# A change to a kernel

A Trainium2 kernel in Tile for eight cores. Each change is traced through the code before it is run; then its result is given, and at the end why.

## The inputs

From the reference program:

~~~python
D_MODEL = 1024
BATCH = 1
SEQ = 1024
DEPTH = 1
N_MLSTM_HEADS = 4
MLSTM_WIDTH = D_MODEL // 2
V_HEAD_DIM = MLSTM_WIDTH // N_MLSTM_HEADS
QK_HEAD_DIM = V_HEAD_DIM // 2
QK_WIDTH = N_MLSTM_HEADS * QK_HEAD_DIM
N_GATES = 4 * N_MLSTM_HEADS
CHUNK = 128
N_FOURIER_GROUPS = 4
FOURIER_WIDTH = D_MODEL - MLSTM_WIDTH
FOURIER_GROUP_DIM = FOURIER_WIDTH // N_FOURIER_GROUPS
MIX_WIDTH = MLSTM_WIDTH + FOURIER_WIDTH
IN_SPLITS = [QK_WIDTH, QK_WIDTH, MLSTM_WIDTH, MLSTM_WIDTH, FOURIER_WIDTH, N_GATES]
IN_COLS = sum(IN_SPLITS)
D_FF = 4 * D_MODEL
N_MOD = 6
ALPHA = (2 * DEPTH) ** 0.25
BETA = (8 * DEPTH) ** -0.25
LN_EPS = 1e-5
kernel_name = "hybrid_mlstm_fnet_deepnorm_adaln_block"
_first_inputs = setup_float32
_narrow_inputs = setup_float32
~~~

The reference program's inputs, by name, type and shape, before any split over the cores:

~~~text
x: bfloat16 [1, 1024, 1024]
c: bfloat16 [1, 1024]
w_ada: bfloat16 [1, 1024, 6144]
b_ada: bfloat16 [1, 6144]
w_in: bfloat16 [1, 1024, 2064]
b_gate: bfloat16 [1, 16]
mlstm_norm_w: bfloat16 [1, 512]
w_out: bfloat16 [1, 1024, 1024]
ln1_g: bfloat16 [1, 1024]
ln1_b: bfloat16 [1, 1024]
w_ff1: bfloat16 [1, 1024, 4096]
b_ff1: bfloat16 [1, 4096]
w_ff2: bfloat16 [1, 4096, 1024]
b_ff2: bfloat16 [1, 1024]
ln2_g: bfloat16 [1, 1024]
ln2_b: bfloat16 [1, 1024]
~~~

## The kernel

This version passes the check below. Parts that the changes do not touch are left out, as marked.

~~~python
import numpy as np
import ml_dtypes
import concourse.bass as bass
import concourse.tile as tile
from concourse import mybir
from concourse.libnrt import PhysicalAddress, get_dma_mask_from_physical, logical_to_physical_core_id
from concourse.kernels.custom_comms.operand import DstId, remote_transfer
F32 = mybir.dt.float32
BF = mybir.dt.bfloat16
ALU = mybir.AluOpType
ACT = mybir.ActivationFunctionType
AX = mybir.AxisListType
ALPHA = 2 ** 0.25
EPS = 1e-5
GROUP = [list(range(8))]
SHARE = {"fo": "P", "fq": "Sw", "rr": "wps", "x1p": "wp", "yy": "wp", "rx": "ln1_t", "h2": "xn", "x1": "qS", "tF": "ab", "pmf": "ab", "pmb": "wv", "tf": "ax"}
def input_shard_spec():
    all8 = ("core_a", "core_b", "hbm")
    return {
        "x": (None, all8, None),
        "w_ff1": (None, None, "hbm"),
        "b_ff1": (None, "hbm"),
        "w_ff2": (None, "hbm", None),
    }
# ... lines 25 to 37 left out
def _peer(phys):
    return phys ^ 1
def _send(cc, arm, dst_phys, src, dst, sem):
    pa = PhysicalAddress.from_phys(dst_phys)
    mask = get_dma_mask_from_physical(arm.pa.phys, dst_phys)
    cc.remote_dma_fused([remote_transfer(
        dst_ids=[DstId(rid=pa.rid, pnc=pa.pnc)], dma_engine_mask=mask,
        remote_sem=sem.sem, src=src, dst=dst)])
    return bin(mask).count("1")
def _swap(tc, cc, src, dst, sem):
    n = 0
    for arm in tc.SwitchCoreId([mybir.EngineType.Pool], n=256):
        n = _send(cc, arm, _peer(arm.pa.phys), src, dst, sem)
    trig = cc.last_trigger
    cc.wait_inc(sem, n, acquire=[dst])
    return trig
def _join(tc, cc, pairs, sem):
    n = 0
    for arm in tc.SwitchCoreId([mybir.EngineType.Pool], n=256):
        h = arm.logical % 2
        n = 0
        for src, dst in pairs:
            for phys in (_peer(arm.pa.phys), arm.pa.phys):
                n += _send(cc, arm, phys, src, dst(h), sem)
    cc.wait_inc(sem, n, acquire=[dst(h) for _, dst in pairs for h in (0, 1)])
def kernel(tc, ins, outs):
    nc = tc.nc
    V, S, G, T = nc.vector, nc.scalar, nc.gpsimd, nc.tensor
# ... lines 66 to 89 left out
    def after(later, earlier):
        tc.add_manual_dep(later.ins, earlier.ins.name, mybir.DependencyInfo(
            mybir.DependencyClass.Sync, mybir.DependencyReason.DATA), reason="order")
    with tc.tile_pool(name="sb", bufs=1) as sb, \
            tc.tile_pool(name="ps", bufs=8, space=bass.MemoryType.PSUM) as pp, \
            tc.manual_schedule(engines={mybir.EngineType.PE, mybir.EngineType.DVE, mybir.EngineType.Activation}):
        def bank(shape=(128, 512), dt=F32):
            return pp.tile(list(shape), dt, name="bank", tag="b")
        def st(shape, dt, name):
            return sb.tile(list(shape), dt, name=name, tag=SHARE.get(name, name))
# ... lines 100 to 106 left out
        w2t = st([128, 16, 1024], BF, "w2t")
# ... lines 108 to 168 left out
        G.tensor_copy(out=selE[0:64, :, 0:64], in_=idt[0:64, 384:392].unsqueeze(2).broadcast_to([64, 8, 64]))
        G.tensor_copy(out=selE[64:128, :, 64:128], in_=idt[64:128, 392:400].unsqueeze(2).broadcast_to([64, 8, 64]))
        def warm(n):
            wb = bank()
            for _ in range(n):
                T.matmul(wb[:], lhsT=wz[:, 0:128], rhs=wz[:], start=True, stop=True)
        def ln_stats(src, name):
            stt = st([128, 2, 6], F32, name + "_st")
            mv = st([128, 2], F32, name + "_mv")
            rs = st([128, 1], F32, name + "_rs")
            V.bn_stats(out=stt[:, 0], in_=src[:, 0:512])
            V.bn_stats(out=stt[:, 1], in_=src[:, 512:1024])
            V.bn_aggr(out=mv[:], in_=stt[:])
            S.activation(out=rs[:], in_=mv[:, 1:2], func=ACT.Ln, bias=epst[:])
            S.activation(out=rs[:], in_=rs[:], func=ACT.Exp, scale=-0.5)
            return mv, rs
        ce = st([128, 8], F32, "ce")
        S.activation(out=ce[:], in_=cvec[:], func=ACT.Exp, scale=-1.0)
        mv, rs = ln_stats(xs, "lnx")
        V.tensor_scalar(out=ce[:], in0=ce[:], scalar1=1.0, scalar2=None, op0=ALU.add)
        V.reciprocal(out=ce[:], in_=ce[:])
        cact = st([128, 8], BF, "cact")
        V.tensor_tensor(out=cact[:], in0=ce[:], in1=cvec[:], op=ALU.mult)
        xn = st([128, 1024], BF, "xn")
        V.tensor_scalar(out=xn[:], in0=xs[:], scalar1=mv[:, 0:1], scalar2=rs[:], op0=ALU.subtract, op1=ALU.mult)
        def gemv(w, b, n, pm, ms):
            for m in ms:
                for k in range(8):
                    T.matmul(pm[:, m:m + 1], lhsT=w[:, k, m * 128:(m + 1) * 128], rhs=cact[:, k:k + 1], start=(k == 0), stop=False)
                T.matmul(pm[:, m:m + 1], lhsT=b[0:1, m * 128:(m + 1) * 128], rhs=one1[:, 0:1], start=False, stop=True)
        hown = st([128, 8, 128], BF, "hown")
        warm(2)
        cf = st([128, 5, 128], F32, "cf")
        V.tensor_copy(out=cf[:, 0:3], in_=idt[:, 0:384].rearrange("p (a b) -> p a b", a=3))
        bigm = st([128, 2, 128], BF, "bigm")
        V.tensor_scalar(out=bigm[:], in0=cf[:, 1:3], scalar1=-30000.0, scalar2=30000.0, op0=ALU.mult, op1=ALU.add)
        for hf in range(2):
# ... lines 206 to 209 left out
            if hf == 0:
                S.copy(out=hown[:, 0:4], in_=pt[:])
            else:
                V.tensor_copy(out=hown[:, 4:8], in_=pt[:])
        pm1 = bank((128, 2))
        gemv(wadaA, badaA, 2, pm1, (0, 1))
        modm = st([128, 2], F32, "modm")
        V.tensor_copy(out=modm[:], in_=pm1[:])
        V.memset(cf[:, 3], 1.0)
        V.tensor_copy(out=cf[:, 4], in_=idt[:, 127::-1])
        idf, triF, triB, ones, flip = [cf[:, i, :] for i in range(5)]
        negm = st([64, 16], F32, "negm")
        V.tensor_copy(out=negm[:], in_=idt[0:64, 400:416])
        selM = st([128, 2, 8], F32, "selM")
        G.tensor_copy(out=selM[:, 0], in_=selE[:, :, 0])
        G.tensor_copy(out=selM[:, 1], in_=selE[:, :, 64])
        def mask(d):
            Mb = bank((128, 4, 128))
            T.matmul(Mb[:], lhsT=idb, rhs=bigm[:, d, :].unsqueeze(1).broadcast_to([128, 4, 128]), start=True, stop=False, skip_group_check=True)
            return Mb
        masks = {(0, 0): mask(0), (1, 1): mask(1)}
        warm(3)
        hall = [w1t[:, i, :].rearrange("p (b c) -> p b c", c=256) for i in range(4)]
        gall = st([128, 8, 16], F32, "gall")
# ... lines 234 to 236 left out
        def scale_wp(k):
            V.tensor_scalar(out=wps[:, k], in0=wp[:, k], scalar1=sc1[:, k:k + 1], scalar2=None, op0=ALU.mult)
        with tc.collective(replica_groups=GROUP, shared_outs=[h_[:] for h_ in hall] + [modA[:], gall[:]], sems=6) as cc:
            def send_h(i):
                return cc.remote_dma_broadcast_einops(hall[i][:], hown[:, 2 * i:2 * i + 2].rearrange("p k s -> p (k s)"), remote_sem=cc.sems[2 + i], repeat="R p f -> S p R f")
            i0 = cc.remote_dma_broadcast_einops(modA[:], modm[:], remote_sem=cc.sems[0], repeat="R p f -> S p R f")
            ih = [send_h(0), send_h(1)]
            cc.wait_inc(cc.sems[0], i0, acquire=[modA[:]])
            mA = modA[:].rearrange("p r m -> p (r m)")
            V.tensor_scalar(out=sc1[:], in0=mA[:, 8:16], scalar1=1.0, scalar2=None, op0=ALU.add)
            w16s = st([128, 8, 16], BF, "w16s")
            V.tensor_tensor(out=w16s[:], in0=w16[:], in1=sc1[:].unsqueeze(2).broadcast_to([128, 8, 16]), op=ALU.mult)
            V.tensor_copy(out=shb[:], in_=mA[:, 0:8])
            pg = bank((128, 16))
            for k in range(8):
                T.matmul(pg[:], lhsT=shb[:, k:k + 1].broadcast_to([128, 128]), rhs=w16[:, k, :], start=(k == 0), stop=False)
            for k in range(8):
                T.matmul(pg[:], lhsT=hown[:, k, :], rhs=w16s[:, k, :], start=False, stop=(k == 7))
            pb = bank((128, 128))
            for k in range(8):
# ... lines 257 to 266 left out
            scale_wp(1)
            V.tensor_tensor(out=gown[:], in0=pg[:], in1=bg16[:], op=ALU.add)
            for k in range(2, 8):
                scale_wp(k)
# ... lines 271 to 286 left out
        def proj(k, what="qv"):
            hv = hall[k // 2][:].rearrange("p r (k s) -> p r k s", k=2)
            if "q" in what:
                T.matmul(qk[:], lhsT=wps[:, k, 128:256], rhs=hv[:, bass.ds(halfp * 4, 4), k % 2, :], start=(k == 0), stop=(k == 7))
            if "v" in what:
                for b in range(8):
                    T.matmul(vz[b // 4][:, b % 4, :], lhsT=hv[:, b, k % 2, :], rhs=wps[:, k, 0:128], start=(k == 0 and b % 4 == 0), stop=(k == 7), skip_group_check=True)
# ... lines 294 to 296 left out
        V.tensor_copy(out=gates[:].rearrange("p d g (c o) -> p c (d g) o", o=1),
                      in_=gall[:].rearrange("p c (g h) -> p c g h", h=4)[:, :, :, bass.ds(headv, 1)])
# ... lines 299 to 301 left out
        V.scalar_tensor_tensor(out=af[:], in0=fgate, scalar=-1.0, in1=fgate, op0=ALU.mult, op1=ALU.max)
        S.activation(out=af[:], in_=af[:], func=ACT.Exp, scale=-1.0)
        S.activation(out=af[:], in_=af[:], func=ACT.Ln, bias=1.0)
        lf = st([128, 2, 8], F32, "lf")
        V.scalar_tensor_tensor(out=lf[:], in0=fgate, scalar=0.0, in1=af[:], op0=ALU.min, op1=ALU.subtract)
        onesv = cf[:, 3, 0:7]
        V.tensor_tensor_scan(out=px[:, 0, 1:8], data0=onesv, data1=lf[:, 0, 0:7], initial=0.0, op0=ALU.mult, op1=ALU.add)
        V.tensor_tensor_scan(out=px[:, 1, 6::-1], data0=onesv, data1=lf[:, 1, 7:0:-1], initial=0.0, op0=ALU.mult, op1=ALU.add)
# ... lines 310 to 315 left out
        V.tensor_copy(out=Fs[:], in_=Fp[:])
        a4 = a2[:, 0:144].rearrange("p (d x) -> p d x", x=72)[:, :, 0:64].rearrange("p d (b e) -> p d b e", e=32)[:, :, :, 0:8]
        V.tensor_tensor(out=a4, in0=igate.unsqueeze(2).broadcast_to([128, 2, 2, 8]), in1=Fs[:].unsqueeze(2).broadcast_to([128, 2, 2, 8]), op=ALU.subtract)
        At = bank((64, 128))
        T.matmul(At[:], lhsT=a2[:, 0:64], rhs=idf, start=True, stop=False)
# ... lines 321 to 325 left out
        ko = st([64, 512], BF, "ko")
        S.activation(out=ko[:], in_=qk[64:128, :], func=ACT.Identity, bias=bqk[64:128, 0:1])
        S.activation(out=qo[:], in_=qk[0:64, :], func=ACT.Identity, bias=bqk[0:64, 1:2], scale=0.125)
        Ml = st([64, 128], F32, "Ml")
        V.tensor_tensor_scan(out=Ml[:], data0=At[:], data1=zer[:], initial=0.0, op0=ALU.max, op1=ALU.max)
        dg = st([16, 16], F32, "dg")
        V.tensor_scalar(out=dg[:], in0=idf[0:16, 0:16], scalar1=Ml[0:16, 127:128], scalar2=None, op0=ALU.mult)
        Xp = bank((64, 16))
        T.matmul(Xp[:], lhsT=ones[0:16, 0:64], rhs=dg[:], start=True, stop=True)
        V.tensor_tensor(out=xm[:, 0:16], in0=Xp[:], in1=negm[:], op=ALU.add)
        pmx = st([64, 1], F32, "pmx")
        V.tensor_reduce(out=pmx[:], in_=xm[:], axis=AX.X, op=ALU.max)
        dgp = st([16, 16], F32, "dgp")
        V.tensor_scalar(out=dgp[:], in0=idf[0:16, 0:16], scalar1=pmx[0:16], scalar2=None, op0=ALU.mult)
        Md = st([64, 128], F32, "Md")
        DD = st([128, 128], BF, "DD")
        V.tensor_scalar(out=Md[:], in0=Ml[:], scalar1=pmx[:], scalar2=pmx[:], op0=ALU.max, op1=ALU.subtract)
        V.tensor_copy(out=DD[0:64], in_=Md[:])
        V.tensor_tensor(out=DD[32:64], in0=Md[32:64], in1=DD[32:64], op=ALU.subtract)
        V.tensor_copy(out=DD[64:128], in_=DD[0:64, ::-1])
        proj(3, "v")
# ... lines 347 to 349 left out
        exb = st([128, 2, 8], F32, "exb")
        V.tensor_tensor(out=exb[:], in0=a4[:, :, 0, :], in1=pmb[:].rearrange("p (d c) -> p d c", d=2), op=ALU.subtract)
        proj(5, "v")
        qT = st([128, 1024], BF, "qT")
# ... lines 354 to 358 left out
        S.copy(out=Atc[:], in_=At[:])
        nA = st([64, 128], F32, "nA")
        LA = st([128, 128], BF, "LA")
        qev = S.activation(out=nA[:], in_=Atc[:], func=ACT.Identity, bias=pmx[:], scale=-1.0)
        S.activation(out=LA[0:64], in_=Atc[:], func=ACT.Identity, bias=pmx[:], scale=-1.0)
        for d_ in (
                nc.sync.dma_start(out=dft[:], in_=d_t[:, :].rearrange("p (a b c) -> p a b c", a=4, b=2)),
                nc.sync.dma_start(out=cdw[:], in_=d_cd[:, :].rearrange("p (a b c) -> p a b c", a=2, b=2)),
                nc.sync.dma_start(out=wo[:, 4:8], in_=win_k[:, 4:8, 1024:1536])):
            after(d_, qev)
        V.tensor_scalar(out=Mx[0:32], in0=Ml[0:32], scalar1=pmx[0:32], scalar2=None, op0=ALU.max)
        dg2 = st([16, 2, 16], F32, "dg2")
        V.tensor_scalar(out=dg2[:, 0], in0=idf[0:16, 0:16], scalar1=Mx[0:16, 127:128], scalar2=None, op0=ALU.mult)
        V.tensor_scalar(out=dg2[:, 1], in0=idf[0:16, 0:16], scalar1=Md[0:16, 127:128], scalar2=-1.0, op0=ALU.mult, op1=ALU.mult)
        V.tensor_copy(out=Mx[64:96], in_=Mx[0:32, ::-1])
        P = st([128, 2, 8, 128], BF, "P")
        eS = st([128, 1024], BF, "eS")
        qS = st([128, 1024], BF, "qS")
        def build_P(hf, d, full=False):
            Mb = masks.pop((hf, d)) if (hf, d) in masks else mask(d)
            if full:
                T.matmul(Mb[:], lhsT=LA[:], rhs=selE[:, 4 * hf:4 * hf + 4, 64 * d:64 * d + 1].broadcast_to([128, 4, 128]), start=False, stop=False, skip_group_check=True)
            for q in range(4):
                T.matmul(Mb[:, q, :], lhsT=selE[:, 4 * hf + q, 64 * d:64 * d + 1].broadcast_to([128, 128]), rhs=DD[:], start=False, stop=(q == 3), skip_group_check=True)
            if full:
                S.activation(out=P[:, d, 4 * hf:4 * hf + 4], in_=Mb[:], func=ACT.Exp, scale=-1.0)
            else:
                for q in range(4):
                    S.activation(out=P[:, d, 4 * hf + q], in_=Mb[:, q], func=ACT.Exp, scale=-1.0, bias=exb[:, d, 4 * hf + q:4 * hf + q + 1])
        def build_eS(hf):
            eb = bank((128, 4, 128))
            for q in range(4):
                T.matmul(eb[:, q, :], lhsT=selE[:, 4 * hf + q, :], rhs=DD[:], start=True, stop=True)
            S.activation(out=eS[:, 512 * hf:512 * hf + 512], in_=eb[:].rearrange("p a b -> p (a b)"), func=ACT.Exp, scale=-1.0)
        proj(6, "v")
        build_P(0, 0)
        V.tensor_tensor(out=LA[32:64], in0=nA[32:64], in1=LA[32:64], op=ALU.subtract)
        V.tensor_copy(out=LA[64:128], in_=LA[0:64, ::-1])
        xp = bank((128, 3, 16))
# ... lines 398 to 400 left out
        ex = st([128, 3, 16], F32, "ex")
        V.tensor_tensor(out=ex[:, 0].rearrange("p (d c) -> p d c", d=2), in0=a4[:, :, 0, :], in1=xp[:, 0, :].rearrange("p (d c) -> p d c", d=2), op=ALU.subtract)
        V.tensor_copy(out=ex[:, 1], in_=xp[:, 1])
        V.scalar_tensor_tensor(out=ex[:, 2], in0=Fs[:].rearrange("p d c -> p (d c)"), scalar=-1.0, in1=xp[:, 2], op0=ALU.mult, op1=ALU.subtract)
        S.activation(out=ex[:], in_=ex[:], func=ACT.Exp)
        exs = ex[:].rearrange("p w (d c) -> p w d c", d=2)
        build_P(1, 1)
        zp = st([128, 2, 4, 64], BF, "zp")
        for g in range(2):
            sl = slice(4 * g, 4 * g + 4)
            V.tensor_tensor(out=vaug[:, sl, 0:64], in0=vz[g][:, :, 0:64], in1=browB[:].unsqueeze(1).broadcast_to([128, 4, 64]), op=ALU.add)
        zs = st([128, 8, 64], BF, "zs")
# ... lines 413 to 416 left out
        G.tensor_tensor(out=zp[:, 0], in0=zs[:, 0:4], in1=zs[:, 4:8], op=ALU.add)
        G.tensor_tensor(out=zp[:, 1], in0=zs[:, 0:4], in1=zs[:, 4:8], op=ALU.subtract)
        ax = st([128, 1024], F32, "ax")
        with tc.collective(replica_groups=GROUP, shared_outs=[abr[:], hr[:], modG[:]], sems=3) as cc:
# ... lines 421 to 431 left out
            for hf in range(2):
                sp = bank((128, 4, 128))
                for q in range(4):
                    cs = slice((4 * hf + q) * 128, (4 * hf + q) * 128 + 128)
                    T.matmul(sp[:, q, :], lhsT=kT[:, cs], rhs=qT[0:64, cs], start=True, stop=True)
                S.copy(out=Ssb[:, 4 * hf:4 * hf + 4], in_=sp[:])
# ... lines 438 to 455 left out
            for k in range(4):
                for i, o in enumerate((Es, Os)):
                    T.matmul(o, lhsT=zp[:, i, k, :], rhs=dft[:, k, i, :], start=(k == 0), stop=(k == 3))
            def v4(ap):
                return ap.rearrange("p (r t) -> p r t", t=64)
            S.copy(out=ab[:, 0:4, 0, 0, :], in_=v4(Es[:, 0:256]))
            S.copy(out=ab[:, 4:8, 0, 0, :], in_=v4(Es[:, 256:0:-1]))
            S.activation(out=ab[:, 0, 0, 0, 0:1], in_=Es[:, 0:1], func=ACT.Identity, bias=bqk[0:64, 2:3])
            modb = st([128, 16], BF, "modb")
            cc.wait_inc(cc.sems[2], i3, acquire=[modG[:]])
# ... lines 466 to 471 left out
            C = st([128, 7, 65], F32, "C")
# ... lines 473 to 476 left out
            def mod_row(n0):
                gbs = []
                for hf in range(2):
                    gb = bank((128, 4, 128))
                    for q in range(4):
                        n = n0 + 4 * hf + q
                        T.matmul(gb[:, q, :], lhsT=modb[:, n:n + 1].broadcast_to([128, 128]), rhs=idb, start=True, stop=True)
                    gbs.append(gb)
                return gbs
            def mod_out(dst, gbs):
                for hf, gb in enumerate(gbs):
                    S.activation(out=dst[:, 512 * hf:512 * hf + 512], in_=gb[:].rearrange("p a b -> p (a b)"), func=ACT.Identity, bias=1.0)
            def weigh(hf, d, eng):
                eng.tensor_tensor(out=Sw[:, d, 4 * hf:4 * hf + 4], in0=Ssb[:, 4 * hf:4 * hf + 4], in1=P[:, d, 4 * hf:4 * hf + 4], op=ALU.mult)
            weigh(0, 0, V)
            c0 = V.tensor_copy(out=C[:, 0], in_=kv[:, 0])
            after(G.tensor_scalar(out=ax[:], in0=xs[:], scalar1=ALPHA, scalar2=None, op0=ALU.mult), c0)
            for d_ in (
                    nc.sync.dma_start(out=wout[:, 4:8], in_=wos[:, 4:8]),
# ... lines 496 to 510 left out
            def gate_o(op_, ks_):
                for k in ks_:
                    T.matmul(op_[:], lhsT=hmo[:, k, :], rhs=wo[:, k, :], start=(k == 0), stop=(k == 7))
# ... lines 514 to 516 left out
            def num(pairs):
                nb = [bank((128, 4, 65)) for _ in pairs]
                for q in range(4):
                    for (hf, d), b_ in zip(pairs, nb):
                        ch = 4 * hf + q
                        T.matmul(b_[:, q, :], lhsT=Sw[:, d, ch, :], rhs=vaug[:, ch, :], start=True, stop=(ch == 7 * d))
                    for (hf, d), b_ in zip(pairs, nb):
                        ch = 4 * hf + q
                        j = (ch - 1) if d == 0 else (6 - ch)
                        if j >= 0:
                            T.matmul(b_[:, q, :], lhsT=qS[64 * d:64 * d + 64, ch * 128:ch * 128 + 128], rhs=Cb[64 * d:64 * d + 64, j, :], start=False, stop=True)
                return nb
            def div(nm):
                for hf in range(2):
                    sl = slice(4 * hf, 4 * hf + 4)
                    for d in range(2):
                        dp = nm[hf, d][:, :, 64:65]
                        V.scalar_tensor_tensor(out=den[:, sl, d:d + 1], in0=dp, scalar=-1.0, in1=flv[:, sl, d:d + 1], op0=ALU.mult, op1=ALU.max)
                for hf in range(2):
                    sl = slice(4 * hf, 4 * hf + 4)
                    for d in range(2):
                        V.tensor_tensor(out=den[:, sl, d:d + 1], in0=nm[hf, d][:, :, 64:65], in1=den[:, sl, d:d + 1], op=ALU.max)
                V.reciprocal(out=den[:], in_=den[:])
                for hf in range(2):
                    sl = slice(4 * hf, 4 * hf + 4)
                    for d in range(2):
                        V.tensor_tensor(out=hd[:, sl, d], in0=nm[hf, d][:, :, 0:64], in1=den[:, sl, d].unsqueeze(2).broadcast_to([128, 4, 64]), op=ALU.mult)
                return V.tensor_tensor(out=hs_[:], in0=hd[:, :, 0], in1=hd[:, :, 1], op=ALU.add)
            def scale_wout(k, eng):
                return eng.tensor_tensor(out=wout[:, k], in0=wout[:, k], in1=g1b[:], op=ALU.mult)
            i1 = cc.remote_dma_broadcast_einops(abr[:], ab[:].rearrange("p r a w t -> p r (a w t)"), remote_sem=cc.sems[0], rearrange="R P S F -> S P R F")
            trig_ab = cc.last_trigger
# ... lines 549 to 560 left out
            eg = st([128, 512], F32, "eg")
            S.activation(out=eg[:], in_=op_[:], func=ACT.Exp, scale=-1.0)
            hs_done = div(nm)
            cc.wait_inc(cc.sems[0], i1, acquire=[abr[:]])
            i2 = cc.remote_dma_broadcast_einops(hr[:], hs_[:], remote_sem=cc.sems[1], rearrange="R P S F -> S P R F")
            trig_h = cc.last_trigger
            k0 = scale_wout(0, V)
            V.tensor_scalar(out=eg[:], in0=eg[:], scalar1=1e18, scalar2=None, op0=ALU.min)
            scale_wout(1, V)
            for k in (3, 2):
# ... lines 571 to 580 left out
        def load_w1(i, dep):
            after(nc.sync.dma_start(out=w1t[:, :, 512 * i:512 * i + 512], in_=w1s[:, :, 512 * i:512 * i + 512]), dep)
# ... lines 583 to 591 left out
        S.copy(out=yT[:, 4:8], in_=fp[:].rearrange("p g t w -> p g (t w)"))
        sg = st([128, 512], BF, "sg")
        S.activation(out=eg[:], in_=eg[:], func=ACT.Ln, bias=1.0)
        S.activation(out=sg[:], in_=eg[:], func=ACT.Exp, scale=-1.0)
        mf = [bank(), bank()]
        for k in range(4, 8):
            for hf in range(2):
                T.matmul(mf[hf][:], lhsT=yT[:, k, :], rhs=wout[:, k, 512 * hf:512 * hf + 512], start=(k == 4), stop=(k == 7))
        tF = st([128, 1024], F32, "tF")
        def fourier(hf):
            hs = slice(512 * hf, 512 * hf + 512)
            V.tensor_tensor(out=tF[:, hs], in0=mf[hf][:], in1=g1b[:, hs], op=ALU.mult)
        hrv = hr[:].rearrange("p (h j) e -> p h (j e)", j=2)
        hst = st([128, 4, 6], F32, "hst")
        hmv = st([128, 4, 2], F32, "hmv")
        hrs = st([128, 4], F32, "hrs")
        yn = st([128, 4, 128], BF, "yn")
        for h in range(4):
            V.bn_stats(out=hst[:, h], in_=hrv[:, h])
        for h in range(4):
            V.bn_aggr(out=hmv[:, h], in_=hst[:, h])
        S.activation(out=hrs[:].unsqueeze(2), in_=hmv[:, :, 1:2], func=ACT.Ln, bias=epst[:])
        S.activation(out=hrs[:], in_=hrs[:], func=ACT.Exp, scale=-0.5)
        gate = st([128, 512], BF, "gate")
        V.tensor_tensor(out=gate[:], in0=sg[:], in1=rows["mlstm_norm_w"][:], op=ALU.mult)
        hnb = st([128, 4], F32, "hnb")
        V.scalar_tensor_tensor(out=hnb[:].unsqueeze(2), in0=hmv[:, :, 0:1], scalar=-1.0, in1=hrs[:].unsqueeze(2), op0=ALU.mult, op1=ALU.mult)
        for h in range(4):
            if h < 2:
                V.tensor_scalar(out=yn[:, h], in0=hrv[:, h], scalar1=hmv[:, h, 0:1], scalar2=hrs[:, h:h + 1], op0=ALU.subtract, op1=ALU.mult)
            else:
                S.activation(out=yn[:, h], in_=hrv[:, h], func=ACT.Identity, scale=hrs[:, h:h + 1], bias=hnb[:, h:h + 1])
        fourier(0)
        V.tensor_tensor(out=yn[:], in0=yn[:], in1=gate[:].rearrange("p (h e) -> p h e", h=4), op=ALU.mult)
        warm(4)
        yp = bank((128, 4, 128), BF)
        for h in range(4):
            T.transpose(yp[:, h, :], yn[:, h, :], idb)
        fourier(1)
        XP = [slice(0, 384), slice(384, 768), slice(768, 1024)]
        for p in XP:
            G.tensor_tensor(out=ax[:, p], in0=ax[:, p], in1=tF[:, p], op=ALU.add)
        V.tensor_copy(out=yT[:, 0:4], in_=yp[:])
        mx = [bank(), bank(), bank()]
        x1p = st([128, 1024], F32, "x1p")
        def stat_tiles(name):
            return st([128, 3], F32, name + "_s"), st([128, 2], F32, name + "_q"), st([128, 6], F32, name + "_c")
        junk = st([128, 640], BF, "junk")
        def squares(src, bias, out_):
            S.activation(out=junk[:, 0:src.shape[1]], in_=src, func=ACT.Square, bias=bias, accum_out=out_)
        def rsqrt(c, q_):
            S.activation(out=c[:, 5:6], in_=q_, func=ACT.Ln, scale=1.0 / 1024, bias=c[:, 4:5])
            S.activation(out=c[:, 5:6], in_=c[:, 5:6], func=ACT.Exp, scale=-0.5)
        def minus_mean(c, s_):
            V.tensor_scalar(out=c[:, 1:2], in0=c[:, 3:4], scalar1=s_[:, 2:3], scalar2=-1.0 / 1024, op0=ALU.add, op1=ALU.mult)
        as_, aq, ac = stat_tiles("sa")
        bs_, bq, bc = stat_tiles("sc")
        ah, bh = st([128, 1], F32, "sa_h"), st([128, 1], F32, "sc_h")
        for i, p in enumerate(XP):
            w = p.stop - p.start
            for k in (0, 1, 3, 2):
                T.matmul(mx[i][:, 0:w], lhsT=yT[:, k, :], rhs=wout[:, k, p], start=(k == 0), stop=(k == 2))
            V.scalar_tensor_tensor(out=x1p[:, p], in0=ax[:, p], scalar=1.0, in1=mx[i][:, 0:w], op0=ALU.mult, op1=ALU.add, accum_out=as_[:, i:i + 1])
            if i == 0:
                V.tensor_scalar(out=ah[:], in0=as_[:, 0:1], scalar1=-1.0 / 384, scalar2=None, op0=ALU.mult)
                squares(x1p[:, p], ah[:], aq[:, 0:1])
            elif i == 1:
                V.tensor_tensor(out=ac[:, 3:4], in0=as_[:, 0:1], in1=as_[:, 1:2], op=ALU.add)
        minus_mean(ac, as_)
        squares(x1p[:, 384:1024], ac[:, 1:2], aq[:, 1:2])
        x1 = st([128, 1024], BF, "x1")
        t1 = st([128, 1024], F32, "ln1_t")
        lg = rows["ln1_g"]
        pg = slice(0, 256)
        G.tensor_tensor(out=t1[:, pg], in0=x1p[:, pg], in1=lg[:, pg], op=ALU.mult)
        def centre(p):
            V.scalar_tensor_tensor(out=t1[:, p], in0=x1p[:, p], scalar=ac[:, 1:2], in1=lg[:, p], op0=ALU.add, op1=ALU.mult)
        V.tensor_scalar(out=ac[:, 0:1], in0=aq[:, 0:1], scalar1=1024 * EPS, scalar2=1.0 / 1024, op0=ALU.add, op1=ALU.mult)
        V.tensor_scalar(out=ac[:, 2:3], in0=ac[:, 1:2], scalar1=ah[:], scalar2=(384 / 1024) ** 0.5, op0=ALU.subtract, op1=ALU.mult)
        centre(slice(256, 640))
        V.scalar_tensor_tensor(out=ac[:, 4:5], in0=ac[:, 2:3], scalar=ac[:, 2:3], in1=ac[:, 0:1], op0=ALU.mult, op1=ALU.add)
        centre(slice(640, 1024))
        rsqrt(ac, aq[:, 1:2])
        mg = st([128, 256], F32, "mg")
        G.tensor_scalar(out=mg[:], in0=lg[:, pg], scalar1=ac[:, 1:2], scalar2=None, op0=ALU.mult)
        G.tensor_tensor(out=t1[:, pg], in0=t1[:, pg], in1=mg[:], op=ALU.add)
        pm2 = bank((128, 3))
        gemv(wadaB, badaB, 3, pm2, (0, 1, 2))
        modm2 = st([128, 3], F32, "modm2")
        mev = V.tensor_copy(out=modm2[:], in_=pm2[:])
        with tc.collective(replica_groups=GROUP, shared_outs=[modB[:]], sems=1, alternate_barrier_sems=True) as cc:
            i3 = cc.remote_dma_broadcast_einops(modB[:], modm2[:], remote_sem=cc.sems[0], repeat="R p f -> S p R f")
            load_w1(2, mev)
            cc.wait_inc(cc.sems[0], i3, acquire=[modB[:]])
        mB = modB[:].rearrange("p r m -> p (r m)")
        sh2 = mB[:, 0:8]
        sc2 = st([128, 8], F32, "sc2")
        G.tensor_scalar(out=sc2[:], in0=mB[:, 8:16], scalar1=1.0, scalar2=None, op0=ALU.add)
        G.tensor_copy(out=modb[:, 8:16], in_=mB[:, 16:24])
        warm(14)
        b1p = bank((128, 16), BF)
        T.transpose(b1p[:], b1r[:], idt[0:16, 0:16])
        b1f = st([128, 16], F32, "b1f")
        g2p = mod_row(8)
        warm(3)
        for i, p in enumerate((slice(512, 640), slice(640, 1024), slice(0, 512))):
            x1_done = V.scalar_tensor_tensor(out=x1[:, p], in0=t1[:, p], scalar=ac[:, 5:6], in1=rows["ln1_b"][:, p], op0=ALU.mult, op1=ALU.add, accum_out=bs_[:, i:i + 1])
            if i == 0:
                G.tensor_scalar(out=bh[:], in0=bs_[:, 0:1], scalar1=-1.0 / 128, scalar2=None, op0=ALU.mult)
            elif i == 1:
                G.tensor_tensor(out=bc[:, 3:4], in0=bs_[:, 0:1], in1=bs_[:, 1:2], op=ALU.add)
                squares(x1[:, 512:1024], bh[:], bq[:, 0:1])
            else:
                squares(x1[:, p], bh[:], bq[:, 1:2])
        minus_mean(bc, bs_)
        V.tensor_scalar(out=bc[:, 0:1], in0=bq[:, 0:1], scalar1=1024 * EPS, scalar2=1.0 / 1024, op0=ALU.add, op1=ALU.mult)
        V.tensor_scalar(out=bc[:, 2:3], in0=bc[:, 1:2], scalar1=bh[:], scalar2=None, op0=ALU.subtract)
        V.tensor_scalar(out=bc[:, 3:4], in0=bh[:], scalar1=bc[:, 1:2], scalar2=None, op0=ALU.subtract)
        V.scalar_tensor_tensor(out=bc[:, 4:5], in0=bc[:, 2:3], scalar=bc[:, 3:4], in1=bc[:, 0:1], op0=ALU.mult, op1=ALU.add)
        rsqrt(bc, bq[:, 1:2])
        load_w1(3, x1_done)
        h2 = st([128, 1024], BF, "h2")
        for hf in range(2):
            V.tensor_scalar(out=h2[:, 512 * hf:512 * hf + 512], in0=x1[:, 512 * hf:512 * hf + 512], scalar1=bc[:, 1:2], scalar2=bc[:, 5:6], op0=ALU.add, op1=ALU.mult)
        h2T = st([128, 8, 128], BF, "h2T")
        via_v = (0, 2, 4, 6, 7)
        slot = {0: (0, 0), 1: (1, 0), 2: (2, 0), 3: (3, 0), 4: (4, 0), 6: (4, 1), 7: (4, 2), 5: (3, 1)}
        tps = [bank((128, n, 128), BF) for n in (1, 1, 1, 2, 3)]
        for k in range(8):
            T.transpose(tps[slot[k][0]][:, slot[k][1], :], h2[:, k * 128:(k + 1) * 128], idb)
        for k in range(8):
            src = tps[slot[k][0]][:, slot[k][1], :]
            if k in via_v:
                h2_done = V.tensor_scalar(out=h2T[:, k], in0=src, scalar1=sc2[:, k:k + 1], scalar2=sh2[:, k:k + 1], op0=ALU.mult, op1=ALU.add)
            else:
                S.activation(out=h2T[:, k], in_=src, func=ACT.Identity, scale=sc2[:, k:k + 1], bias=sh2[:, k:k + 1])
        S.copy(out=b1f[:], in_=b1p[:])
        mod_out(g2b, g2p)
        h2P = st([128, 8, 128], BF, "h2P")
        with tc.collective(replica_groups=GROUP, shared_outs=[h2P[:]], sems=1, alternate_barrier_sems=True) as cc:
            _swap(tc, cc, h2T[:].rearrange("p k s -> p (k s)"), h2P[:].rearrange("p k s -> p (k s)"), cc.sems[0])
        pmf = st([128, 2, 3, 128], F32, "pmf")
        pmb = st([128, 2, 3, 128], BF, "pmb")
        for h in range(2):
            V.tensor_tensor(out=pmf[:, 0, 0, 64 * h:64 * h + 64], in0=idf[:, 0:64], in1=idf[:, 64:128], op=ALU.add)
        V.tensor_tensor(out=pmf[:, 1, 0, 0:32], in0=pmf[:, 0, 0, 0:32], in1=pmf[:, 0, 0, 32:64], op=ALU.add)
        for h in range(1, 4):
            pm_done = V.tensor_copy(out=pmf[:, 1, 0, 32 * h:32 * h + 32], in_=pmf[:, 1, 0, 0:32])
        for t, w_ in ((0, 512), (1, 256)):
            V.tensor_scalar(out=pmf[:, t, 1], in0=pmf[:, t, 0], scalar1=-0.5 / 1024, scalar2=None, op0=ALU.mult)
            V.scalar_tensor_tensor(out=pmf[:, t, 2], in0=idf, scalar=0.5 / w_, in1=pmf[:, t, 1], op0=ALU.mult, op1=ALU.add)
            V.tensor_scalar(out=pmf[:, t, 1], in0=pmf[:, t, 0], scalar1=1.0 / 1024, scalar2=None, op0=ALU.mult)
        V.tensor_copy(out=pmb[:], in_=pmf[:])
        for i in range(4):
            after(nc.sync.dma_start(out=w2t[:, 4 * i:4 * i + 4], in_=w2s[:, 4 * i:4 * i + 4]), pm_done)
            if i == 3:
                after(nc.sync.dma_start(out=rows["b_ff2"][:], in_=ins["b_ff2"][:, :].broadcast_to([128, 1024])), pm_done)
        for nm in ("ln2_g", "ln2_b"):
            for h in range(2):
                after(nc.sync.dma_start(out=rows[nm][64 * h:64 * h + 64], in_=ins[nm][:, 512 * h:512 * h + 512].broadcast_to([64, 512])), pm_done)
            for h in range(4):
                after(nc.sync.dma_start(out=rows[nm + "q"][32 * h:32 * h + 32], in_=ins[nm][:, 256 * h:256 * h + 256].broadcast_to([32, 256])), pm_done)
        def scale_w2(ks_, eng):
            for k in ks_:
                eng.tensor_tensor(out=w2t[:, k], in0=w2t[:, k], in1=g2b[:], op=ALU.mult)
        def ff1(hsrc, name, act, per_group):
            r = st([128, 16, 128], BF, name)
            for q4 in range(4):
                fb = bank((128, 4, 128))
                for q, k in ([(q, k) for k in range(8) for q in range(4)] if q4 == 0 else [(q, k) for q in range(4) for k in range(8)]):
                    qq = 4 * q4 + q
                    st_ = (k == 0 and q == 0) if q4 == 0 else (k == 0)
                    T.matmul(fb[:, q, :], lhsT=w1t[:, k, qq * 128:qq * 128 + 128], rhs=hsrc[:, k, :], start=st_, stop=(k == 7), skip_group_check=(q4 == 0))
                for q in range(4):
                    qq = 4 * q4 + q
                    if q4 in act:
                        S.activation(out=r[:, qq], in_=fb[:, q], func=ACT.Relu, bias=b1f[:, qq:qq + 1])
                    else:
                        V.tensor_scalar(out=r[:, qq], in0=fb[:, q], scalar1=b1f[:, qq:qq + 1], scalar2=0.0, op0=ALU.add, op1=ALU.max)
                V.tensor_tensor(out=r[:, 4 * q4:4 * q4 + 4], in0=r[:, 4 * q4:4 * q4 + 4], in1=r[:, 4 * q4:4 * q4 + 4], op=ALU.mult)
                per_group(q4)
            return r
        scale_w2((3, 7, 11, 15), G)
        rr = st([128, 1024], F32, "rr")
        G.tensor_tensor(out=rr[:], in0=g2b[:], in1=rows["b_ff2"][:], op=ALU.mult)
        early, late = {3: (0, 1, 2)}, {0: (4, 5, 6), 1: (8, 9, 10), 3: (12, 13, 14)}
        fo = ff1(h2T, "fo", (0, 2), lambda q: scale_w2(early.get(q, ()), V))
        fq = ff1(h2P, "fq", (1, 3), lambda q: scale_w2(late.get(q, ()), V))
        rx = st([128, 2, 512], F32, "rx")
        def fill_rx(r0, n, out_):
            w = 8 * n
            for h in range(128 // n):
                V.scalar_tensor_tensor(out=out_[n * h:n * h + n], in0=x1[r0:r0 + n, w * h:w * h + w], scalar=ALPHA, in1=rr[r0:r0 + n, w * h:w * h + w], op0=ALU.mult, op1=ALU.add)
        fill_rx(0, 64, rx[:, 0])
        fill_rx(64, 32, rx[:, 1, 0:256])
        def ff2(r, r0, n, yb, step=None):
            w = 8 * n
            for k in range(16):
                for h in range(128 // n):
                    T.matmul(yb[n * h:n * h + n], lhsT=r[:, k, r0:r0 + n], rhs=w2t[:, k, w * h:w * h + w], start=(k == 0), stop=(k == 15))
                if step is not None:
                    step(k)
        snd = st([128, 2, 512], BF, "snd")
        rcv = st([128, 2, 512], BF, "rcv")
        yy = st([128, 2, 512], F32, "yy")
        fin = st([128, 2, 512], BF, "fin")
        lc = st([128, 3, 8], F32, "lc")
        lcb = st([128, 3, 4], BF, "lcb")
        junk = st([128, 512], BF, "fjunk")
        tf = st([128, 2, 512], F32, "tf")
        class Last:
            def __init__(self, t):
                self.n = 64 if t == 0 else 32
                self.w = 8 * self.n
                cs = slice(0, 512) if t == 0 else slice(256 * t - 256, 256 * t)
                self.yy, self.rx, self.tf, self.fin = [a[:, min(t, 1), cs] for a in (yy, rx, tf, fin)]
                self.c = lc[:, t]
                self.g, self.b = [rows[nm + ("" if t == 0 else "q")] for nm in ("ln2_g", "ln2_b")]
                self.mats = (pmf if t == 2 else pmb)[:, min(t, 1)]
                self.parts = 1 if t == 2 else 2
                self.cb = lcb[:, t]
                self.sc = 0.5 / self.w ** 0.5
            def rows(self, yb):
                c = self.c
                V.scalar_tensor_tensor(out=self.yy, in0=yb, scalar=1.0, in1=self.rx, op0=ALU.mult, op1=ALU.add, accum_out=c[:, 0:1])
                V.tensor_scalar(out=c[:, 1:2], in0=c[:, 0:1], scalar1=-self.sc / self.w, scalar2=None, op0=ALU.mult)
                S.activation(out=junk[:, 0:self.w], in_=self.yy, func=ACT.Square, scale=self.sc, bias=c[:, 1:2], accum_out=c[:, 2:3])
                self.split(0, 0)
            def split(self, i, o):
                if self.parts == 2:
                    V.tensor_copy(out=self.cb[:, o:o + 1], in_=self.c[:, i:i + 1])
                    V.tensor_tensor(out=self.cb[:, o + 1:o + 2], in0=self.c[:, i:i + 1], in1=self.cb[:, o:o + 1], op=ALU.subtract)
            def joined(self, out_, mat, i, o):
                for n in range(self.parts):
                    T.matmul(out_, lhsT=self.mats[:, mat, :], rhs=self.c[:, i:i + 1] if self.parts == 1 else self.cb[:, o + n:o + n + 1], start=(n == 0), stop=(n == self.parts - 1))
            def means(self):
                c = self.c
                mp = bank((128, 2))
                for i in range(2):
                    self.joined(mp[:, i:i + 1], 1 + i, 0, 0)
                V.tensor_copy(out=c[:, 3:5], in_=mp[:])
                V.scalar_tensor_tensor(out=c[:, 5:6], in0=c[:, 4:5], scalar=c[:, 4:5], in1=c[:, 2:3], op0=ALU.mult, op1=ALU.add)
                self.split(5, 2)
                V.scalar_tensor_tensor(out=self.tf, in0=self.yy, scalar=c[:, 3:4], in1=self.g[:], op0=ALU.subtract, op1=ALU.mult)
            def finish(self):
                c = self.c
                vp = bank((128, 1))
                self.joined(vp[:], 0, 5, 2)
                S.activation(out=c[:, 6:7], in_=vp[:], func=ACT.Ln, bias=epst[:], scale=self.w / 256.0)
                S.activation(out=c[:, 7:8], in_=c[:, 6:7], func=ACT.Exp, scale=-0.5)
            def result(self):
                c = self.c
                V.scalar_tensor_tensor(out=self.fin, in0=self.tf, scalar=c[:, 7:8], in1=self.b[:], op0=ALU.mult, op1=ALU.add)
# ... lines 845 to 848 left out
        def arms(tc_, n=256):
            for arm in tc_.SwitchCoreId([mybir.EngineType.Pool], n=n):
                rank = arm.logical % 8
                base = arm.logical - rank
                yield arm, rank, (lambda r, base=base, arm=arm: logical_to_physical_core_id(base + r, arm.node_id_4 & 1, trn_type="TRN2"))
        def bits(phys, r):
            return bin(get_dma_mask_from_physical(phys(r), phys(0))).count("1")
        with tc.collective(replica_groups=GROUP, shared_outs=[rcv[:], fA[:], fB[:], fC[:]], sems=8, alternate_barrier_sems=True) as cc:
            def collect(last, dst, sems, local=None):
                n, w = last.n, last.w
                per = 128 // n
                for arm, rank, phys in arms(tc):
                    mask = get_dma_mask_from_physical(arm.pa.phys, phys(0))
                    on = [i for i in range(16) if mask >> i & 1]
                    pa = PhysicalAddress.from_phys(phys(0))
                    p0 = n * (rank % per)
                    cc.remote_dma_fused([remote_transfer(
                        dst_ids=[DstId(rid=pa.rid, pnc=pa.pnc)], dma_engine_mask=sum(1 << i for i in on[h::per]), remote_sem=sems[rank // 4 % len(sems)].sem,
                        src=last.fin[n * h:n * h + n], dst=dst[p0:p0 + n, rank // per, w * h:w * h + w]) for h in range(per)], **({} if local is None else {'local_sem': local}))
            def receive(last, dst, sems):
                per = 128 // last.n
                for arm, rank, phys in arms(tc):
                    if rank == 0:
                        for g in range(2):
                            m = 4 // per
                            cc.wait_inc(sems[g], sum(bits(phys, r) for r in range(4 * g, 4 * g + 4)), acquire=[dst[:, m * g:m * g + m]])
            def step(k):
                if k == 7:
                    la.means()
# ... lines 878 to 886 left out
            yq = bank((128, 2, 256))
            ff2(fq, 64, 32, yq[:, 0], step)
            ff2(fq, 96, 32, yq[:, 1], lambda k: la.finish() if k == 1 else None)
            la.result()
            S.copy(out=snd[:, 1], in_=yq[:].rearrange("p a b -> p (a b)"))
            collect(la, fA, cc.sems[2:3], cc.sems[7])
            _swap(tc, cc, snd[:, 1], rcv[:, 1], cc.sems[1])
            for arm, rank, phys in arms(tc):
                cc.wait_inc(cc.sems[7], bin(get_dma_mask_from_physical(arm.pa.phys, phys(0))).count("1"), acquire_for_writing=[la.fin], block_collective=True)
                if rank == 0:
                    cc.wait_inc(cc.sems[2], sum(bits(phys, r) for r in range(8)), acquire=[fA[:]])
            yb = [bank((128, 256)), bank((128, 256))]
            ff2(fo, 64, 32, yb[0])
            def join(t, l_):
                V.tensor_tensor(out=l_.rx, in0=l_.rx, in1=rcv[:, 1, 256 * t:256 * t + 256], op=ALU.add)
            def step_b(k):
                if k == 6:
                    lb.means()
                if k == 13:
                    lb.finish()
            join(0, lb)
            lb.rows(yb[0][:])
            join(1, lc_)
            ff2(fo, 96, 32, yb[1], step_b)
            lc_.rows(yb[1][:])
            lb.result()
            collect(lb, fB, cc.sems[3:5])
# ... lines 914 to 919 left out
        for g in range(4):
            nc.sync.dma_start(out=outv[0:64, 2 * g:2 * g + 2].rearrange("t r c -> r t c"), in_=fA[:, g])
        for r0, f in ((64, fB), (96, fC)):
            for g in range(2):
                (nc.sync, nc.scalar)[g].dma_start(out=outv[r0:r0 + 32, 4 * g:4 * g + 4].rearrange("t r c -> r t c"), in_=f[:, g])
~~~

## The check

Each version is built for the chip and then run in the instruction-level simulator with its race detector on. The run must end, and the outputs must be finite and agree with the reference within bounds. A version can fail by a data race, a semaphore race, a deadlock, NaN or inf, wrong values, a read of memory that it has not written, or a refusal by the build. The simulator fills memory that was never written with NaN and refuses most reads of bytes that still belong to an earlier tile. Tile gives a tile its slot at its first write; tiles of one tag take their slots in the order in which the code first writes them, while other ready work may be reordered; a deadlock over slots is found when the kernel is built. The race detector takes semaphore waits and drains, with what follows from them, as order. Queue order serves between TensorE's matmuls and transposes, except in the row-tile case below; on another engine it does not order a compute instruction's write after an earlier compute instruction's read, whatever the distance. It also counts as data races, when nothing orders them, two engines on one PSUM bank and 32-partition quadrant, reads included; two matmuls from different row tiles of one tiling mode into one bank and quadrant; and two Pool instructions in which different Q7 cores both read or both write the same 16 partitions, the cores being counted from each operand's start partition. A wait on an engine's compute instruction covers its earlier compute instructions. Most reads of SBUF or PSUM bytes last written under another tensor's name are refused, padding included.

## Change 1, to the kernel above

~~~diff
--- before.py
+++ after.py
@@ -635,12 +635,12 @@
         mx = [bank(), bank(), bank()]
         x1p = st([128, 1024], F32, "x1p")
         def stat_tiles(name):
-            return st([128, 3], F32, name + "_s"), st([128, 2], F32, name + "_q"), st([128, 6], F32, name + "_c")
+            return st([128, 3], F32, name + "_s"), st([128, 3], F32, name + "_q"), st([128, 6], F32, name + "_c")
         junk = st([128, 640], BF, "junk")
-        def squares(src, bias, out_):
-            S.activation(out=junk[:, 0:src.shape[1]], in_=src, func=ACT.Square, bias=bias, accum_out=out_)
-        def rsqrt(c, q_):
-            S.activation(out=c[:, 5:6], in_=q_, func=ACT.Ln, scale=1.0 / 1024, bias=c[:, 4:5])
+        def squares(src, bias, out_, scale=1.0):
+            S.activation(out=junk[:, 0:src.shape[1]], in_=src, func=ACT.Square, scale=scale, bias=bias, accum_out=out_)
+        def rsqrt(c, q_, scale):
+            S.activation(out=c[:, 5:6], in_=q_, func=ACT.Ln, scale=scale, bias=c[:, 4:5])
             S.activation(out=c[:, 5:6], in_=c[:, 5:6], func=ACT.Exp, scale=-0.5)
         def minus_mean(c, s_):
             V.tensor_scalar(out=c[:, 1:2], in0=c[:, 3:4], scalar1=s_[:, 2:3], scalar2=-1.0 / 1024, op0=ALU.add, op1=ALU.mult)
@@ -653,26 +653,26 @@
                 T.matmul(mx[i][:, 0:w], lhsT=yT[:, k, :], rhs=wout[:, k, p], start=(k == 0), stop=(k == 2))
             V.scalar_tensor_tensor(out=x1p[:, p], in0=ax[:, p], scalar=1.0, in1=mx[i][:, 0:w], op0=ALU.mult, op1=ALU.add, accum_out=as_[:, i:i + 1])
             if i == 0:
-                V.tensor_scalar(out=ah[:], in0=as_[:, 0:1], scalar1=-1.0 / 384, scalar2=None, op0=ALU.mult)
-                squares(x1p[:, p], ah[:], aq[:, 0:1])
+                V.tensor_scalar(out=ah[:], in0=as_[:, 0:1], scalar1=-1.0 / (384 * 32), scalar2=None, op0=ALU.mult)
             elif i == 1:
                 V.tensor_tensor(out=ac[:, 3:4], in0=as_[:, 0:1], in1=as_[:, 1:2], op=ALU.add)
+            squares(x1p[:, p], ah[:], aq[:, i:i + 1], 1.0 / 32)
         minus_mean(ac, as_)
-        squares(x1p[:, 384:1024], ac[:, 1:2], aq[:, 1:2])
         x1 = st([128, 1024], BF, "x1")
         t1 = st([128, 1024], F32, "ln1_t")
         lg = rows["ln1_g"]
-        pg = slice(0, 256)
+        pg = slice(0, 384)
         G.tensor_tensor(out=t1[:, pg], in0=x1p[:, pg], in1=lg[:, pg], op=ALU.mult)
         def centre(p):
             V.scalar_tensor_tensor(out=t1[:, p], in0=x1p[:, p], scalar=ac[:, 1:2], in1=lg[:, p], op0=ALU.add, op1=ALU.mult)
-        V.tensor_scalar(out=ac[:, 0:1], in0=aq[:, 0:1], scalar1=1024 * EPS, scalar2=1.0 / 1024, op0=ALU.add, op1=ALU.mult)
-        V.tensor_scalar(out=ac[:, 2:3], in0=ac[:, 1:2], scalar1=ah[:], scalar2=(384 / 1024) ** 0.5, op0=ALU.subtract, op1=ALU.mult)
-        centre(slice(256, 640))
-        V.scalar_tensor_tensor(out=ac[:, 4:5], in0=ac[:, 2:3], scalar=ac[:, 2:3], in1=ac[:, 0:1], op0=ALU.mult, op1=ALU.add)
-        centre(slice(640, 1024))
-        rsqrt(ac, aq[:, 1:2])
-        mg = st([128, 256], F32, "mg")
+        V.tensor_scalar(out=ac[:, 2:3], in0=ah[:], scalar1=32.0, scalar2=ac[:, 1:2], op0=ALU.mult, op1=ALU.subtract)
+        V.tensor_scalar(out=ac[:, 3:4], in0=ah[:], scalar1=-32.0, scalar2=ac[:, 1:2], op0=ALU.mult, op1=ALU.add)
+        centre(slice(384, 512))
+        V.tensor_scalar(out=ac[:, 0:1], in0=aq[:, 0:1], scalar1=aq[:, 1:2], scalar2=EPS, op0=ALU.add, op1=ALU.add)
+        V.scalar_tensor_tensor(out=ac[:, 4:5], in0=ac[:, 2:3], scalar=ac[:, 3:4], in1=ac[:, 0:1], op0=ALU.mult, op1=ALU.add)
+        centre(slice(512, 1024))
+        rsqrt(ac, aq[:, 2:3], 1.0)
+        mg = st([128, 384], F32, "mg")
         G.tensor_scalar(out=mg[:], in0=lg[:, pg], scalar1=ac[:, 1:2], scalar2=None, op0=ALU.mult)
         G.tensor_tensor(out=t1[:, pg], in0=t1[:, pg], in1=mg[:], op=ALU.add)
         pm2 = bank((128, 3))
@@ -693,22 +693,21 @@
         T.transpose(b1p[:], b1r[:], idt[0:16, 0:16])
         b1f = st([128, 16], F32, "b1f")
         g2p = mod_row(8)
-        warm(3)
+        warm(2)
         for i, p in enumerate((slice(512, 640), slice(640, 1024), slice(0, 512))):
             x1_done = V.scalar_tensor_tensor(out=x1[:, p], in0=t1[:, p], scalar=ac[:, 5:6], in1=rows["ln1_b"][:, p], op0=ALU.mult, op1=ALU.add, accum_out=bs_[:, i:i + 1])
-            if i == 0:
-                G.tensor_scalar(out=bh[:], in0=bs_[:, 0:1], scalar1=-1.0 / 128, scalar2=None, op0=ALU.mult)
-            elif i == 1:
-                G.tensor_tensor(out=bc[:, 3:4], in0=bs_[:, 0:1], in1=bs_[:, 1:2], op=ALU.add)
+            if i == 1:
+                V.tensor_scalar(out=bh[:], in0=bs_[:, 0:1], scalar1=-1.0 / 128, scalar2=None, op0=ALU.mult)
+                V.tensor_tensor(out=bc[:, 3:4], in0=bs_[:, 0:1], in1=bs_[:, 1:2], op=ALU.add)
                 squares(x1[:, 512:1024], bh[:], bq[:, 0:1])
-            else:
+            elif i == 2:
                 squares(x1[:, p], bh[:], bq[:, 1:2])
         minus_mean(bc, bs_)
         V.tensor_scalar(out=bc[:, 0:1], in0=bq[:, 0:1], scalar1=1024 * EPS, scalar2=1.0 / 1024, op0=ALU.add, op1=ALU.mult)
         V.tensor_scalar(out=bc[:, 2:3], in0=bc[:, 1:2], scalar1=bh[:], scalar2=None, op0=ALU.subtract)
         V.tensor_scalar(out=bc[:, 3:4], in0=bh[:], scalar1=bc[:, 1:2], scalar2=None, op0=ALU.subtract)
         V.scalar_tensor_tensor(out=bc[:, 4:5], in0=bc[:, 2:3], scalar=bc[:, 3:4], in1=bc[:, 0:1], op0=ALU.mult, op1=ALU.add)
-        rsqrt(bc, bq[:, 1:2])
+        rsqrt(bc, bq[:, 1:2], 1.0 / 1024)
         load_w1(3, x1_done)
         h2 = st([128, 1024], BF, "h2")
         for hf in range(2):
@@ -784,13 +783,14 @@
                 V.scalar_tensor_tensor(out=out_[n * h:n * h + n], in0=x1[r0:r0 + n, w * h:w * h + w], scalar=ALPHA, in1=rr[r0:r0 + n, w * h:w * h + w], op0=ALU.mult, op1=ALU.add)
         fill_rx(0, 64, rx[:, 0])
         fill_rx(64, 32, rx[:, 1, 0:256])
+        KS = list(range(14)) + [15, 14]
         def ff2(r, r0, n, yb, step=None):
             w = 8 * n
-            for k in range(16):
+            for i, k in enumerate(KS):
                 for h in range(128 // n):
-                    T.matmul(yb[n * h:n * h + n], lhsT=r[:, k, r0:r0 + n], rhs=w2t[:, k, w * h:w * h + w], start=(k == 0), stop=(k == 15))
+                    T.matmul(yb[n * h:n * h + n], lhsT=r[:, k, r0:r0 + n], rhs=w2t[:, k, w * h:w * h + w], start=(i == 0), stop=(i == 15))
                 if step is not None:
-                    step(k)
+                    step(i)
         snd = st([128, 2, 512], BF, "snd")
         rcv = st([128, 2, 512], BF, "rcv")
         yy = st([128, 2, 512], F32, "yy")
~~~

### Trace

1. Hunks in diff order.
 - `stat_tiles`: the `_q` tile goes from [128, 2] to [128, 3] F32, so `aq` and `bq` each have three columns.
 - `squares` gains `scale`; `rsqrt` takes its `Ln` scale as an argument.
 - In the `XP` loop, `ah` becomes -sum0/(384*32), and `squares` runs on each of the three slices into `aq[:, i:i + 1]` with scale 1/32. The 640-wide call goes.
 - `pg` goes from 256 to 384 columns, and `mg` with it. The `centre` slices become 384:512 and 512:1024. The scalars in `ac` are reformed, and `rsqrt(ac, aq[:, 2:3], 1.0)` ends the chain.
 - `warm(3)` becomes `warm(2)`. `bh` and the sum into `bc[:, 3:4]` move from Pool to VectorE, both at i == 1.
 - `ff2` walks `KS`, with start, stop and `step` keyed on position `i`.

2. `XP` loop, first trip: p = 0:384, w = 384. The matmuls use k = 0, 1, 3, 2 into `mx[0]`, then VectorE writes `x1p[:, 0:384]` and `as_[:, 0:1]`. `ah` = -m0/32, m0 being the mean of the first 384 columns. `squares` then gives sum((x/32 - m0/32)^2) = sum((x - m0)^2)/1024 into column 0. Middle trip: columns 384:768, `ac[:, 3:4]` = s0 + s1, and `squares` reuses `ah` into column 1. Last trip: 768:1024, w = 256, no branch taken, column 2. Is `ah` written before its first read? Yes, by the i == 0 branch above the call. All three columns of `aq` are written. `junk` is 640 wide, and the widest `src.shape[1]` is 384.

3. Variance algebra. `minus_mean` gives `ac[:, 1]` = (s0 + s1 + s2)·(-1/1024) = -m. Column 2 = 32·ah - ac1 = -m0 + m. Column 3 = -32·ah + ac1 = m0 - m. Column 0 = aq0 + aq1 + EPS. Column 4 = (m - m0)(m0 - m) + column 0 = aq0 + aq1 + EPS - (m - m0)^2. `Ln` takes 1.0·aq2 + column 4, which is the mean of (x - m0)^2 over 1024 columns, less (m - m0)^2, plus EPS: var + EPS. Is a factor of 1024 counted twice? The 1/32 inside the square already supplies it, and the caller passes 1.0, so it is counted once. The shift m0 is close to m, so little cancels in fp32 and the argument of `Ln` stays positive. This place is closed by `rsqrt(ac, aq[:, 2:3], 1.0)`.

4. Column 3 of `ac` is overwritten after `minus_mean` reads it. The check does not let VectorE queue order cover a write after a read. Between the two sits the column 2 instruction, which takes `ac[:, 1:2]` as `scalar2`, written by `minus_mean`. The Trainium skill says a same-engine read-after-write on VectorE is not made safe by the automatic DRAIN after each op, and that a semaphore removes the stale read. The tile dependency tracking emits that wait, so `minus_mean` is complete before the column 3 write. Columns 0 and 4 follow as tracked reads: column 0 waits for the first two ACT accumulations, and the final `Ln` reads the third together with column 4.

5. Could the new order of ACT and VectorE form a cycle? ACT needs `x1p` slices and `ah`, all issued earlier on VectorE. `minus_mean` needs no ACT result. Column 0 needs ACT columns 0 and 1, which depend on nothing after them. `rsqrt` comes last on ACT. No backward edge exists. The three `junk` writes are tracked writes of one tile, and nothing reads them.

6. Operand rules. `scalar1=32.0` with `scalar2=ac[:, 1:2]` is an immediate plus one pointer scalar. `scalar1=aq[:, 1:2]`, `scalar2=EPS` is the reverse mix. All are F32 [P, 1] at 4-byte steps, starting at partition 0, so no quadrant differs. ACTIVATE with an immediate scale and a pointer bias is a form the Trainium skill allows.

7. Coverage of `t1`: Pool writes 0:384, `centre` writes 384:512 and 512:1024. That makes 384 + 128 + 512 = 1024, with no gap or overlap. Pool's product needs only `x1p[:, 0:384]`. `mg` is [128, 384] and `lg[:, pg]` is 384 wide, so shapes match: x·g + g·(-m) = (x - m)·g. The x1 loop reads `t1[:, 0:512]` on its last trip, tracked after Pool's in-place add. Both Pool operand sets start at partition 0, so each core keeps its own 16 partitions. SBUF grows by 512 B per partition for `mg`, plus at most padding for the `_q` tiles. The total cannot be formed, since many allocations are left out.

8. x1 loop. Trip 0 writes `x1[:, 512:640]` and `bs_[:, 0:1]`. Trip 1 writes 640:1024 and `bs_[:, 1:2]`, then `bh` = -bs0/128, `bc[:, 3:4]` = bs0 + bs1, and `squares` over 512:1024 into `bq[:, 0:1]`. Trip 2 writes 0:512 and `squares` into `bq[:, 1:2]`. Is `bh` written before both readers? It is, on trip 1, directly above the first. The default scale 1.0 leaves raw sums, and `rsqrt(bc, bq[:, 1:2], 1.0 / 1024)` with `bc[:, 0:1]` = (bq0 + 1024·EPS)/1024 is consistent with that. `bq` column 2 is never written, but neither is it read. The `bc[:, 3:4]` rewrite follows the column 2 instruction, which reads `bc[:, 1:2]` from `minus_mean`, so the wait of step 4 applies here too.

9. `warm(2)` still takes one bank, so the order of first writes under tag "b" is unaltered; only one repeated matmul into that bank goes.

10. `ff2`: i = 0 gives k = 0 with start. i = 7 gives k = 7. i = 13 gives k = 13, i = 14 gives k = 15, and i = 15 gives k = 14 with stop. All 16 slices are summed once. Each h at i = 0 clears its own quadrants: n = 64 gives partitions 0:64 and 64:128, and n = 32 gives one quadrant each. `yq[:, 1]` starts only after `yq[:, 0]` has finished its sums in the shared bank, so clearing bits loses nothing; the Trainium skill says data are not cleared. Is `w2t[:, 14]` scaled by then? `late` at q4 = 3 scales 12, 13, 14 inside the `fq` call, before any `ff2`. Slice 15 is scaled by Pool earlier and is tracked. `step(i)` keeps the positions 6, 7 and 13 where they were; lines 878 to 886 are left out, but a position argument runs 0 to 15 as before.

11. Weighing. No fault was found. The riskiest new access is the overwrite of `ac[:, 3:4]` after `minus_mean` reads it, closed by the column 2 line that reads `ac[:, 1:2]` first. What remains is the unseen SBUF total against 512 B of growth. The forecast is that the version passes.

Verdict before the run: it passes the check (chance of passing: 91 in 100).

### Result

The version passed the check.

## Why change 1 passed

A near version read memory that it had not written, or went out of bounds:

~~~text
concourse.bass_interp.WorkerFailure: Worker process crashed during simulation: 1 (exit code 1), 2 (exit code 1), 3 (exit code 1), 4 (exit code 1), 5 (exit code 1), 7 (exit code 1), 8 (exit code 1)
Worker 1 raised RuntimeError: Attempt to read data for sbuf tensor sc_c_2366 (id: 123) accessed memory that's uninitialized
(The other workers' errors are in this exception's `raised`, and on stderr.)
~~~

From that version to this one:

~~~diff
--- before.py
+++ after.py
@@ -703,4 +703,10 @@
             elif i == 2:
                 squares(x1[:, p], bh[:], bq[:, 1:2])
+        minus_mean(bc, bs_)
+        V.tensor_scalar(out=bc[:, 0:1], in0=bq[:, 0:1], scalar1=1024 * EPS, scalar2=1.0 / 1024, op0=ALU.add, op1=ALU.mult)
+        V.tensor_scalar(out=bc[:, 2:3], in0=bc[:, 1:2], scalar1=bh[:], scalar2=None, op0=ALU.subtract)
+        V.tensor_scalar(out=bc[:, 3:4], in0=bh[:], scalar1=bc[:, 1:2], scalar2=None, op0=ALU.subtract)
+        V.scalar_tensor_tensor(out=bc[:, 4:5], in0=bc[:, 2:3], scalar=bc[:, 3:4], in1=bc[:, 0:1], op0=ALU.mult, op1=ALU.add)
+        rsqrt(bc, bq[:, 1:2], 1.0 / 1024)
         load_w1(3, x1_done)
         h2 = st([128, 1024], BF, "h2")
~~~

The result holds because every column of `bc` that is read has been written under that name first. The tile `sc_c` is `bc`, made by `stat_tiles("sc")`. In the near version the six-line block from `minus_mean(bc, bs_)` to `rsqrt(bc, bq[:, 1:2], 1.0 / 1024)` is missing, so only `bc[:, 3:4]` is written, at `i == 1`. The `h2` loop then takes `scalar1=bc[:, 1:2], scalar2=bc[:, 5:6]`. The message names a read of uninitialized `sc_c`; the message does not name the instruction, but with the block gone no other printed line reads `bc`, so the read is that one. In this version `minus_mean` writes column 1, the next lines write columns 0, 2, 3 and 4, and `rsqrt` writes column 5 before `h2` reads it. The deciding rule, from the check and the message, is that the simulator refuses most reads of memory never written, that of a VectorE scalar operand in SBUF such as `bc[:, 1:2]` included.

The other risk is the algebra of `ac`. `ah` is -m0/32, and the squares at 1/32 already carry the division by 1024. `(m - m0)*(m0 - m)` removes the shift, so `rsqrt(ac, aq[:, 2:3], 1.0)` sees the variance plus `EPS`. All three `aq` columns are filled by `aq[:, i:i + 1]`.

On a chip. No chip run of this version is shown, and a pass in the simulator leaves that open.

The trace in hindsight. The forecast was right. No step that decides the outcome is false. Step 2's widest `src.shape[1]` of 384 holds only for the `XP` loop: the x1 loop passes `squares` slices of 512 columns, which also fit in the 640 of `junk`. Step 3 decided the values of the first norm, and step 8 the second: it traced `bh`, `bq` and the `bc` scalars through to `rsqrt`, though it did not follow columns 1 and 5 of `bc` to the `h2` read, where the near version broke. Step 3's remark that m0 is close to m is a guess about the inputs. The pass settles, for these inputs, the doubt over the unseen SBUF total in step 7, and that over `step` positions in step 10, whose lines 878 to 886 are left out.

To carry over. When a change reworks a chain of small statistics columns, list each column's writer and check that it precedes the first reader; a chain left out leaves a read of unwritten SBUF.
